# A change to a kernel

A Trainium2 kernel in raw Bass. Each change is traced through the code before it is run; then its result is given, and at the end why.

## The inputs

From the reference program:

~~~python
D_MODEL = 2048
BATCH = 1
SEQ = 512
DEPTH = 1
DEC_BATCH = 1
DEC_SEQ = 64
PAST_LEN = 128
CHUNK = 64
N_META = 16
HEAD_DIM = 64
MIX_WIDTH = D_MODEL
FOX_WIDTH = MIX_WIDTH // 2
SWA_WIDTH = MIX_WIDTH - FOX_WIDTH
N_FOX_HEADS = FOX_WIDTH // HEAD_DIM
N_SWA_HEADS = SWA_WIDTH // HEAD_DIM
N_SWA_KV = N_SWA_HEADS // 4
SWA_GROUP = N_SWA_HEADS // N_SWA_KV
SWA_KV_WIDTH = N_SWA_KV * HEAD_DIM
WINDOW = 128
WINDOW_CHUNKS = WINDOW // CHUNK
N_BUCKETS = 32
MAX_DISTANCE = 128
Q_BLOCK = 128
ALPHA = (2 * DEPTH) ** 0.25
BETA = (8 * DEPTH) ** -0.25
LN_EPS = 1e-5
NEG = -1e30
SCALE = HEAD_DIM ** -0.5
SPLIT_SIZES = (FOX_WIDTH, FOX_WIDTH, FOX_WIDTH, FOX_WIDTH, N_FOX_HEADS,
               SWA_WIDTH, SWA_KV_WIDTH, SWA_KV_WIDTH, SWA_WIDTH)
IN_COLS = sum(SPLIT_SIZES)
kernel_name = "hybrid_fox_swa_streaming_step"
_drawn_inputs = setup_inputs
def setup_inputs(seed: int = 0) -> dict:
    key = jax.random.key(seed)
    ks = jax.random.split(key, 16)
    swa_len = min(WINDOW, PAST_LEN)
    f32 = jnp.float32
    return {
        "x_prompt": jax.random.normal(ks[0], (BATCH, SEQ, D_MODEL), f32),
        "x_sample": jax.random.normal(ks[1], (DEC_BATCH, DEC_SEQ, D_MODEL), f32),
        "cache_fox_k": jax.random.normal(ks[2], (DEPTH, DEC_BATCH, PAST_LEN, N_FOX_HEADS, HEAD_DIM), f32),
        "cache_fox_v": jax.random.normal(ks[3], (DEPTH, DEC_BATCH, PAST_LEN, N_FOX_HEADS, HEAD_DIM), f32),
        "cache_fox_logf": jax.nn.log_sigmoid(2.0 + jax.random.normal(ks[4], (DEPTH, DEC_BATCH, PAST_LEN, N_FOX_HEADS), f32)),
        "cache_swa_k": jax.random.normal(ks[5], (DEPTH, DEC_BATCH, swa_len, N_SWA_KV, HEAD_DIM), f32),
        "cache_swa_v": jax.random.normal(ks[6], (DEPTH, DEC_BATCH, swa_len, N_SWA_KV, HEAD_DIM), f32),
        "meta_tokens": jax.random.normal(ks[7], (N_META, D_MODEL), f32),
        "w_in": jax.random.normal(ks[8], (DEPTH, D_MODEL, IN_COLS), f32) * D_MODEL ** -0.5,
        "b_forget": 2.0 + 0.5 * jax.random.normal(ks[9], (DEPTH, N_FOX_HEADS), f32),
        "swa_sinks": 0.5 * jax.random.normal(ks[10], (DEPTH, N_SWA_HEADS), f32),
        "rel_bias": 0.1 * jax.random.normal(ks[11], (N_BUCKETS, N_SWA_HEADS), f32),
        "w_out": jax.random.normal(ks[12], (DEPTH, MIX_WIDTH, D_MODEL), f32) * (MIX_WIDTH ** -0.5 * BETA),
        "ln_g": 1.0 + 0.05 * jax.random.normal(ks[13], (DEPTH, D_MODEL), f32),
        "ln_b": 0.02 * jax.random.normal(ks[14], (DEPTH, D_MODEL), f32),
    }
def setup_inputs(seed=0):
    import zlib
    import numpy as np
    out = dict(_drawn_inputs(seed))
    spreads = {}
    factors = {'cache_fox_k': 4.382,
     'cache_fox_v': 3.027,
     'cache_fox_logf': 8.0,
     'swa_sinks': 52.661,
     'rel_bias': 24.237,
     'ln_b': 2.793}
    for name, (base, spread) in spreads.items():
        noise = np.random.default_rng([zlib.crc32(name.encode()), seed]).standard_normal(out[name].shape)
        drawn = base * np.exp(spread * noise) if base else spread * noise
        out[name] = __import__('jax').numpy.asarray(drawn.astype(out[name].dtype))
    for name, factor in factors.items():
        out[name] = (out[name] * factor).astype(out[name].dtype)
    return out
~~~

## The kernel

This version passes the check below. Parts that the changes do not touch are left out, as marked.

~~~python
from contextlib import ExitStack
import numpy as np
import concourse.bass as bass
from concourse import mybir
F32 = mybir.dt.float32
F32R = mybir.dt.float32r
ALU = mybir.AluOpType
ACT = mybir.ActivationFunctionType
AX = mybir.AxisListType.X
P = 128
D_MODEL = 2048
SEQ, DEC_SEQ, PAST, N_META = 512, 64, 128, 16
HD, CHUNK = 64, 64
N_HEADS = 16
WINDOW = 128
N_BUCKETS, MAX_DISTANCE = 32, 128
SCALE = HD ** -0.5
# ... lines 18 to 20 left out
KO = D_MODEL // P
TOK = N_META + SEQ + DEC_SEQ
NQ = SEQ + DEC_SEQ
NEW = N_META + SEQ
C_LEN = NEW + PAST + DEC_SEQ
C_SAMPLE = NEW
FOX_PAIRS = SWA_PAIRS = N_HEADS // 2
PAIRS = FOX_PAIRS + SWA_PAIRS
KV_SETS = FOX_PAIRS + 2
PROJ_TILES = 4 * FOX_PAIRS + 2 * 2 + 2 * SWA_PAIRS
NT = D_MODEL // 512
OUT_TILES = 4 * NT
W_TILES = PROJ_TILES + OUT_TILES
W_LEN = KO * P
X_PARTS = 8
# ... lines 36 to 41 stand in the diff
UNITS = [(index, head) for index in range(5) for head in range(2)]
QTILE = [3, 2, 1, 0, 4]
V_NEW, V_CACHE = 5, 6
def t5_bucket(rel):
    half, exact = N_BUCKETS // 2, N_BUCKETS // 4
    n = abs(rel)
# ... lines 48 to 53 left out
def bias_runs():
    buckets = [t5_bucket(i - 255) for i in range(REL)]
    cuts = [0] + [i for i in range(1, REL) if buckets[i] != buckets[i - 1]] + [REL]
    return [(a, b, buckets[a]) for a, b in zip(cuts, cuts[1:])]
class Fox:
# ... lines 59 to 63 left out
    def first(u):
# ... lines 65 to 98 left out
class Stretch:
    def __init__(self, tiles, n0, own=None, pair=None, kv=None, kind=None, g=None, kvs=None,
                 turn_before=None, keep=False, first=False, final=False):
        self.tiles, self.n0, self.own, self.pair, self.kv = tiles, n0, own, pair, kv
        self.kind, self.g, self.kvs = kind, g, kvs
        self.turn_before, self.keep, self.first, self.final = turn_before, keep, first, final
# ... lines 105 to 111 left out
            score, turn, value = [[min(u + c, self.steps - 1) for u in range(10)] for c in (1, 4, 7)]
        self.score_at, self.turn_at, self.value_at = score, turn, value
        self.out_at = None if kind is None or keep else value[-1] + 2
        self.before_at = 0 if final else 2
# ... lines 116 to 126 stand in the diff
        return 6 if self.final else 4 + p % 2
    def value_bank(self, u):
        return 7 if self.final else 6 + u % 2
    def heads_bank(self, part):
        return (6 if self.final else 4) + part
def build(nc, xT, w_all, w_ff, b_f, lf_cache, k_cache, v_cache, sinks, rel, keep_k, keep_v,
          x_p, x_s, ln_g, ln_b, y_p, y_s, fkT, fvT, lf_out, skT, svT, kept_k, kept_v):
    ctx = ExitStack()
    with ctx:
        place = [(nc.sbuf_base + 63) // 64 * 64]
        def sb(name, shape, dt, at=None):
            size = int(np.prod(shape[1:])) * 4
            if at is None:
                at = place[0]
                place[0] += (size + 31) // 32 * 32
            return nc.alloc_sbuf_tensor_at(name, shape, dt, offset=at)
        def sem(name):
            return ctx.enter_context(nc.semaphore(name))
        xh = sb("xh", [P, KO, TOK], F32R)
        xl = sb("xl", [P, KO, TOK], F32R)
        w_raw_at = place[0]
        w_raw = [sb(f"w_raw{i}", [P, W_LEN], F32) for i in range(2)]
        wh = [sb(f"wh{i}", [P, W_LEN], F32R) for i in range(2)]
        wl = [sb(f"wl{i}", [P, W_LEN], F32R) for i in range(2)]
        stage_at = place[0]
        x_raw = sb("x_raw", [P, KO, TOK], F32)
        mixT = sb("mixT", [P, KO, TOK], F32, at=stage_at)
        rows = sb("rows", [P, MT, D_MODEL], F32, at=stage_at)
        attention_at = place[0] = stage_at + MT * D_MODEL * 4
        cqp = sb("cqp", [P, 5, 2], F32)
        kT = sb("kT", [P, TOK], F32)
        vT = sb("vT", [P, TOK], F32)
        qT = sb("qT", [P, NQ], F32)
        kc = sb("kc", [P, PAST], F32)
# ... lines 161 to 166 stand in the diff
        g_tmp = sb("g_tmp", [P, 2, NQ // 2], F32)
        cq = sb("cq", [P, 5, N_HEADS], F32)
        ident = sb("ident", [P, P], F32)
        causal = sb("causal", [P, P], F32)
        cT = sb("cT", [N_HEADS, C_LEN], F32)
        sink = sb("sink", [P, N_HEADS], F32)
        small = sb("small", [P, 64], F32)
        bf = sb("bf", [N_HEADS, 1], F32)
# ... lines 175 to 181 stand in the diff
        ones = cbc[0:16, 0, 0:TOK]
        lfT = kT[0:16, :]
        more_at, norm_at = attention_at, attention_at + 4 * 4 * W_LEN
        wh += [sb(f"wh{2 + i}", [P, W_LEN], F32R, at=more_at + 2 * i * 4 * W_LEN) for i in range(2)]
        wl += [sb(f"wl{2 + i}", [P, W_LEN], F32R, at=more_at + (2 * i + 1) * 4 * W_LEN) for i in range(2)]
# ... lines 187 to 190 left out
        gain = sb("gain", [P, D_MODEL], F32, at=w_raw_at)
        shift = sb("shift", [P, D_MODEL], F32, at=w_raw_at + 4 * W_LEN)
        ps = ctx.enter_context(nc.psum_tensor("ps", [P, 8, 512], F32))
        T_BANK, O_BANK = 4, 6
        c_rows = nc.dram_tensor("c_rows", [N_HEADS, C_LEN], F32, kind="Internal").ap()
# ... lines 196 to 207 stand in the diff
        bias_made, bias_stored, bias_copied = sem("bias_made"), sem("bias_stored"), sem("bias_copied")
        constants, ones_made = sem("constants"), sem("ones_made")
        row_terms_loaded = sem("row_terms_loaded")
        k_cached, v_cached = sem("k_cached"), sem("v_cached")
        k_stored, v_stored, kept_stored = sem("k_stored"), sem("v_stored"), sem("kept_stored")
        pair_terms = sem("pair_terms")
        silu_tanh = sem("silu_tanh")
        scored, score_read, masked, max_ready = sem("scored"), sem("score_read"), sem("masked"), sem("max_ready")
        max_raw, exp_done, sink_done, total_done, recip_done = (
            sem(n) for n in ("max_raw", "exp_done", "sink_done", "total_done", "recip_done"))
        turned, turned_read = sem("turned"), sem("turned_read")
        valued, value_read = sem("valued"), sem("value_read")
        heads_turned, gated = sem("heads_turned"), sem("gated")
# ... lines 221 to 229 left out
        def whole(engine, run):
# ... lines 231 to 233 left out
            for m in range(2):
                first, n0 = FOX_PAIRS + 4 * m, 4 * FOX_PAIRS + 10 * m
                run(Stretch("vgqk", n0, own=Swa, pair=first, kv=FOX_PAIRS + m, kind=Swa if m else Fox,
                            g=first - 1, kvs=FOX_PAIRS + m, turn_before=first - 2 if m else None, keep=True))
                with engine.Fori(first + 1, first + 4) as g:
                    run(Stretch("gq", 2 * g + (n0 + 2 - 2 * first), own=Swa, pair=g, kind=Swa, g=g - 1,
                                kvs=FOX_PAIRS + m + 1, turn_before=g - 2, keep=True))
            run(Stretch("", PROJ_TILES, kind=Swa, g=PAIRS - 1, kvs=KV_SETS, turn_before=PAIRS - 2, final=True))
        def span(kind_of_tile, h):
# ... lines 243 to 248 stand in the diff
                weights(PROJ_TILES + t + 1, (t + 1) % 2, r // 2, out_free(0, t + 1) if t else None)
        def out_free(nt, q, back=2):
            before, a = divmod(q - back, 4)
            return (out_summed, MT * (nt + before + 1)) if a == 3 else (out_tile_done, 3 * (nt + before) + a + 1)
# ... lines 253 to 256 left out
            return (MT + m) % 8
        def row_range(m):
            return slice(0, P) if m < 4 else slice(P - DEC_SEQ, P)
# ... lines 260 to 278 stand in the diff
                sp.dma_start(dst[:], src.partition_broadcast(P)).then_inc(norm_loaded, 16)
            for m in range(MT):
                for half in range(2):
                    c = slice(half * (D_MODEL // 2), (half + 1) * (D_MODEL // 2))
                    sp.wait_ge(normed, 2 * m + half + 1)
                    out = y_p[m * P:(m + 1) * P, c] if m < 4 else y_s[:, c]
                    sp.dma_start(out, rows[row_range(m), m, c]).then_inc(y_stored, 16)
# ... lines 286 to 294 stand in the diff
            nc.gpsimd.memset(causal[:], 0.0).then_inc(constants, 1)
            pool.wait_ge(constants, 2)
            nc.gpsimd.memset(bias[0:CHUNK, :, 3 * CHUNK:], NEG).then_inc(constants, 1)
            pool.wait_ge(constants, 3)
            nc.gpsimd.memset(bias[CHUNK:P, :, 0:CHUNK], NEG).then_inc(constants, 1)
            pool.wait_ge(constants, 4)
            nc.gpsimd.affine_select(out=ident[:], in_=ident[:], compare_op=ALU.not_equal, fill=1.0, base=0,
                                    pattern=[[-1, P]], channel_multiplier=1).then_inc(constants, 1)
            nc.gpsimd.affine_select(out=causal[:], in_=causal[:], compare_op=ALU.is_ge, fill=NEG, base=0,
                                    pattern=[[-1, P]], channel_multiplier=1).then_inc(constants, 1)
            pool.wait_ge(bias_made, 1)
            pool.dma_start(rel_rows, bias_rows).then_inc(bias_stored, 16)
            pool.wait_ge(c_ready, 3)
# ... lines 308 to 311 left out
            def load_bias(g):
                for i, (a, b, lo, hi) in enumerate(((0, CHUNK, 0, 3 * CHUNK), (CHUNK, P, CHUNK, 2 * P))):
                    base = rel_copies[bass.ds(2 * g - 2 * FOX_PAIRS, 2), a, P - 1 - a + lo:P - a + lo]
                    src = bass.AP(tensor=base.tensor, offset=base.offset,
# ... lines 316 to 361 left out
            for m in range(MT):
# ... lines 363 to 366 left out
                src = x_p[m * P:(m + 1) * P, :] if m < 4 else x_s
                pool.dma_start(rows[row_range(m), m, :], src).then_inc(rows_loaded, 16)
            for s, n in ((v_stored, KV_SETS), (k_stored, KV_SETS), (kept_stored, 2), (lf_stored, 1)):
                pool.wait_ge(s, 16 * n)
        @block.scalar
        def _(act):
# ... lines 373 to 379 stand in the diff
                nc.scalar.activation(wh[slot][:, a:a + W_LEN // 2], w_raw[raw][:, a:a + W_LEN // 2],
                                     ACT.Copy).then_inc(w_high, 1)
            def evacuate(st, k, h):
                tile, n = st.tiles[k], st.n0 + k
                act.wait_ge(projected[h], n + 1)
                first, width = span(tile, h)
                src = ps[:, st.bank(k, h), 0:width]
                if tile == "g":
                    nc.scalar.activation(g_tmp[:, h, :], src, ACT.Tanh, scale=0.5).then_inc(silu_tanh, 1)
                elif tile == "q":
                    nc.scalar.activation(qT[:, first - N_META:first - N_META + width], src, ACT.Copy,
                                         scale=SCALE).then_inc(evacuated[h], 1)
                else:
                    dst, stored = (kT, k_stored) if tile == "k" else (vT, v_stored)
                    if h == 0 and st.kind is not None:
                        act.wait_ge(stored, 16 * st.kv)
                    if h == 0 and st.first and tile == "k":
                        act.wait_ge(lf_stored, 16)
                    nc.scalar.activation(dst[:, first:first + width], src, ACT.Copy).then_inc(evacuated[h], 1)
            def probabilities(st, u):
                index, head = UNITS[u]
                tile, slot, n = QTILE[index], u % 5, 10 * st.g + u + 1
# ... lines 402 to 409 left out
            def keep_turned(st, u):
# ... lines 411 to 415 left out
                for i, piece in enumerate(st.kind.blocks(tile)):
                    p = st.kind.first(u) + i
                    act.wait_ge(turned, st.kind.base(st.g) + p + 1)
                    bank = st.turn_bank(p)
                    j = 0
                    while j < len(piece):
# ... lines 422 to 425 left out
                        src = ps[0:w, bank, j * P:k * P].rearrange("p (b q) -> p b q", q=P)[:, :, 0:q]
                        ins = nc.scalar.activation(pt[0:w, u % 2, b + j:b + k, 0:q], src, ACT.Copy)
                        j = k
                    ins.then_inc(turned_read, 1)
                    b += len(piece)
            def normalize(st, u):
                index, head = UNITS[u]
                slot, n = u % 5, 10 * st.g + u + 1
                q = P if QTILE[index] < 4 else DEC_SEQ
                act.wait_ge(valued, n)
# ... lines 436 to 448 stand in the diff
                    if r == 0 and 1 <= k <= len(st.tiles):
                        evacuate(st, k - 1, 1)
# ... lines 451 to 457 stand in the diff
                        keep_turned(st, u)
                    for u in st.at(st.value_at, s - 1):
                        normalize(st, u)
                    if st.final:
# ... lines 462 to 477 stand in the diff
            with act.Fori(1, NT - 1) as nt:
                for q in range(1, 5):
                    for half in range(2):
                        weights_high(PROJ_TILES + 4 * nt + q, q % 4, half, out_free(nt, q))
# ... lines 482 to 491 left out
        def _(dve):
            def weights_low(n, slot, half, free=None):
                dve.wait_ge(w_high, 2 * n + half + 1)
                a = slice(half * (W_LEN // 2), (half + 1) * (W_LEN // 2))
                nc.vector.tensor_tensor(wl[slot][:, a], w_raw[slot % 2][:, a], wh[slot][:, a].bitcast(F32),
                                        ALU.subtract).then_inc(w_low, 1)
            def silu(st, k, h):
                dve.wait_ge(silu_tanh, 2 * st.pair + h + 1)
                nc.vector.scalar_tensor_tensor(out=at_pair(st.pair, h * (NQ // 2), NQ // 2), in0=g_tmp[:, h, :],
                                               scalar=1.0, in1=ps[:, st.bank(k, h), 0:NQ // 2], op0=ALU.add,
                                               op1=ALU.mult).then_inc(evacuated[h], 1)
# ... lines 503 to 551 left out
            def reciprocals(st, u):
                slot, n = u % 5, 10 * st.g + u + 1
# ... lines 554 to 562 left out
                nc.vector.reciprocal(rc, t).then_inc(recip_done, 1)
            def gate_heads(st, g):
                for i, (first, width) in enumerate(((0, SEQ), (SEQ, DEC_SEQ))):
                    dve.wait_ge(heads_turned, 2 * g + i + 1)
                    m = at_pair(g, first, width)
                    nc.vector.scalar_tensor_tensor(out=m, in0=ps[:, st.heads_bank(i), 0:width], scalar=0.5, in1=m,
                                                   op0=ALU.mult, op1=ALU.mult).then_inc(gated, 1)
            def keep_values(st):
                for i, (rows_, b0, n, bank, j) in enumerate(((N_META, 0, 1, 0, 0), (P, 1, 3, 0, 1),
                                                           (P, 4, 1, 1, 0), (DEC_SEQ, 5, 1, 1, 1))):
                    dve.wait_ge(v_turned, 2 * st.kv + bank + 1)
# ... lines 574 to 579 stand in the diff
                                        ALU.subtract).then_inc(mix_low, 1)
            def run(st):
                if st.final:
# ... lines 583 to 589 stand in the diff
                    if r == 0 and 1 <= k <= len(st.tiles) and st.tiles[k - 1] == "g":
# ... lines 591 to 596 stand in the diff
                        reciprocals(st, u)
                    if st.turn_before is not None and s == st.before_at:
                        gate_heads(st, st.turn_before)
                    if s == st.out_at:
                        gate_heads(st, st.g)
                    if s == st.v_at:
                        keep_values(st)
                    if st.final:
# ... lines 605 to 658 stand in the diff
                return rows[row_range(m), m, bass.ds(nt * 512, 512)]
            def add_residual(nt, m, bank):
                dve.wait_ge(out_summed, MT * nt + m + 1)
                row = at_column_tile(m, nt)
                nc.vector.scalar_tensor_tensor(out=row, in0=row, scalar=ALPHA, in1=ps[row_range(m), bank, :],
                                               op0=ALU.mult, op1=ALU.add).then_inc(residual, 1)
# ... lines 665 to 686 left out
            for m in range(MT):
# ... lines 688 to 694 left out
                nc.vector.reciprocal(rstd[r, 1, m:m + 1], rstd[r, 0, m:m + 1]).then_inc(rstd_ready, 1)
                dve.wait_ge(norm_loaded, 32)
                halves = [slice(i * (D_MODEL // 2), (i + 1) * (D_MODEL // 2)) for i in range(2)]
                for c in halves:
                    nc.vector.scalar_tensor_tensor(out=rows[r, m, c], in0=rows[r, m, c], scalar=moments[r, m, 0:1],
                                                   in1=gain[r, c], op0=ALU.subtract,
                                                   op1=ALU.mult).then_inc(centred, 1)
                dve.wait_ge(rstd_ready, m + 1)
                for i, c in enumerate(halves):
                    dve.wait_ge(centred, 2 * m + i + 1)
                    nc.vector.scalar_tensor_tensor(out=rows[r, m, c], in0=rows[r, m, c], scalar=rstd[r, 1, m:m + 1],
                                                   in1=shift[r, c], op0=ALU.mult, op1=ALU.add).then_inc(normed, 1)
# ... lines 707 to 727 stand in the diff
                q = P if tile < 4 else DEC_SEQ
                if u == 0:
                    for h in range(2):
                        pe.wait_ge(evacuated[h], st.n0)
# ... lines 732 to 737 left out
                elif st.kind is Swa and tile:
                    first = N_META + P * (tile - 1)
# ... lines 740 to 742 left out
                for i, piece in enumerate(pieces):
# ... lines 744 to 748 left out
                    for key, at in piece:
                        ins = nc.tensor.matmul(ps[0:q, st.score_bank(p), at:at + key.shape[1]], query, key,
                                               start=True, stop=True)
                    ins.then_inc(scored, 1)
            def turn(st, u):
                index, head = UNITS[u]
# ... lines 755 to 797 left out
            def turn_values(st):
# ... lines 799 to 802 left out
                for bank, blocks in enumerate((((0, N_META), (N_META, P), (N_META + P, P), (N_META + 2 * P, P)),
                                               ((N_META + 3 * P, P), (NEW, DEC_SEQ)))):
                    for j, (first, w) in enumerate(blocks):
                        ins = nc.tensor.transpose(ps[0:w, T_BANK + bank, j * P:(j + 1) * P],
                                                  vT[:, first:first + w], ident[:])
                    ins.then_inc(v_turned, 1)
            def out_group(tile, slot, ko, m, bank):
# ... lines 810 to 812 left out
                for i, (a, b) in enumerate(((xh, wh), (xh, wl), (xl, wh))):
                    ins = nc.tensor.matmul(ps[:, bank, :], a[:, ko, q0:q0 + P], b[slot][:, w],
# ... lines 815 to 820 left out
            def out_step(s):
                for i in range(GROUPS * s, GROUPS * (s + 1)):
# ... lines 823 to 826 left out
                    if ko == 0:
                        if m < 2:
                            pe.wait_ge(evacuated[m], PROJ_TILES)
                        else:
                            pe.wait_ge(score_read if m < 4 else turned_read, Swa.base(PAIRS - 1))
                    ins = out_group(t, t % 2, ko, m, m)
                    if ko == KO - 1:
                        ins.then_inc(out_summed, 1)
# ... lines 835 to 841 stand in the diff
                    for u in st.at(st.turn_at, s):
                        turn(st, u)
                    for u in st.at(st.score_at, s):
                        score(st, u)
                    if st.turn_before is not None and s == st.before_at:
                        turn_heads(st, st.turn_before)
                    if s == st.out_at:
                        turn_heads(st, st.g)
                    if s == st.v_at:
# ... lines 851 to 875 stand in the diff
                    q = ko // 4
                    out_chunk_waits(4 * nt + q, ko)
                    for m in range(MT):
                        if ko == 0:
                            pe.wait_ge(residual, MT * (nt - 1) + m + 1)
                        ins = out_group(4 * nt + q, q, ko, m, m)
                        if ko == KO - 1:
                            ins.then_inc(out_summed, 1)
                        elif ko % 4 == 3 and m == MT - 1:
                            ins.then_inc(out_tile_done, 1)
            for m in range(MT):
                if last_bank(m) < MT:
                    pe.wait_ge(residual, MT * (NT - 2) + last_bank(m) + 1)
                for ko in range(KO):
                    if m == 0:
                        out_chunk_waits(4 * (NT - 1) + ko // 4, ko)
                    ins = out_group(4 * (NT - 1) + ko // 4, ko // 4, ko, m, last_bank(m))
# ... lines 893 to 898 left out
def kernel(x_prompt, x_sample, cache_fox_k, cache_fox_v, cache_fox_logf, cache_swa_k, cache_swa_v,
# ... lines 900 to 903 left out
    width = N_HEADS * HD
    kv_width = width // 4
    start = np.cumsum([0, width, width, width, width, N_HEADS, width, kv_width, kv_width])
    fq, fk, fv, fg, ff, sq, sk, sv, sg = start
# ... lines 908 to 925 left out
    w_all = np.concatenate([w_proj.reshape(PROJ_TILES, P, W_LEN), w_o.reshape(OUT_TILES, P, W_LEN)])
# ... lines 927 to 929 left out
    def cached_keys(c):
        return c.transpose(1, 2, 0).reshape(-1, P, PAST)
    def cached_values(c):
        return c.reshape(PAST, -1, P).transpose(1, 0, 2)
# ... lines 934 to 940 stand in the diff
        "v_cache": np.concatenate([cached_values(fv_c), cached_values(sv_c)]),
        "sinks": np.asarray(swa_sinks)[0][swa],
        "rel": np.asarray(rel_bias)[:, swa].T,
        "keep_k": sk_c[DEC_SEQ:].reshape(PAST - DEC_SEQ, kv_width),
        "keep_v": sv_c[DEC_SEQ:].reshape(PAST - DEC_SEQ, kv_width),
# ... lines 946 to 956 left out
    ins, args = {}, {}
    for name, a in arrays.items():
        ins[f"in_{name}"] = np.ascontiguousarray(a)
        args[name] = nc.dram_tensor(f"in_{name}", a.shape, F32, kind="ExternalInput").ap()
    for name, shape in outputs.items():
        args[name] = nc.dram_tensor(f"out_{name}", shape, F32, kind="ExternalOutput").ap()
# ... lines 963 to 979 left out
~~~

## The check

Each version is built for the chip and then run in the instruction-level simulator with its race detector on. The run must end, and the outputs must be finite and agree with the reference within bounds. A version can fail by a data race, a semaphore race, a deadlock, NaN or inf, wrong values, a read of memory that it has not written, or a refusal by the build. The simulator fills memory that was never written with NaN and refuses most reads of bytes that still belong to an earlier tile.

## Change 1, to the kernel above

~~~diff
--- before.py
+++ after.py
@@ -36,6 +36,7 @@
 MT = 5
 REL = 384
 STEPS = 8
+GATES_AT = (2 * STEPS + 1, 2 * STEPS + 4, 2 * STEPS + 6, 3 * STEPS + 4)
 GROUPS = 4
 OUT_STEPS = KO * MT // GROUPS
 TILE_STEPS = OUT_STEPS // 4
@@ -116,11 +117,12 @@
         self.v_at = None
         if "v" in tiles:
             self.v_at = value[-1] + 3 if kind else 20
+        self.begin = 2 * STEPS if first else 0
         self.end = max(self.steps, (self.out_at or 0) + 1)
     def at(self, plan, s):
         return [u for u in range(10) if self.kind and plan[u] == s]
     def bank(self, k, h):
-        return h
+        return 2 + h if self.first and k == 1 else h
     def score_bank(self, p):
         return 5 if self.final else 2 + p % 2
     def turn_bank(self, p):
@@ -161,6 +163,7 @@
         v_nat = sb("v_nat", [P, 7, P], F32)
         tb = sb("tb", [P, 5, TOK], F32)
         pt = sb("pt", [P, 2, 5, P], F32)
+        cbc_at = place[0]
         cbc = sb("cbc", [P, 2, C_LEN], F32)
         bias = sb("bias", [P, 2, 2 * P], F32)
         o_nat = sb("o_nat", [P, 5, P], F32)
@@ -175,7 +178,8 @@
         assert place[0] <= nc.sbuf_usable_end, place[0]
         neg_max, total, recip = small[:, 0:5], small[:, 8:13], small[:, 16:21]
         sink_exp, sink_pair, neg_sink = small[:, 24:29], small[:, 32:34], small[:, 34:36]
-        wff = o_nat[:, 0:2, :].rearrange("p a b -> p (a b)")
+        wff_parts = sb("wff_parts", [P, KO, 3, N_HEADS], F32R, at=cbc_at + C_LEN * 4)
+        wff = o_nat[:, 0:2, :].rearrange("p a (b c) -> p (a b) c", c=N_HEADS)
         bias_rows, relT, lfc = pt[0:16, 0, 0:3, :], pt[0:16, 1, 0, 0:32], pt[0:16, 1, 1, :]
         bias_rows = bias_rows.rearrange("p a b -> p (a b)")
         z, e, u1, wk, az = (tb[0:16, i, :] for i in range(5))
@@ -196,12 +200,14 @@
         rel_rows = nc.dram_tensor("rel_rows", [N_HEADS, REL], F32, kind="Internal").ap()
         rel_copies = nc.dram_tensor("rel_copies", [N_HEADS, P, REL], F32, kind="Internal").ap()
         x_loaded = [sem(f"x_loaded{i}") for i in range(X_PARTS)]
-        small_loaded = sem("small_loaded")
+        wff_loaded, small_loaded = sem("wff_loaded"), sem("small_loaded")
+        wff_high, wff_low = sem("wff_high"), sem("wff_low")
         w_loaded = [sem("w_loaded0"), sem("w_loaded1")]
         x_high, x_low = sem("x_high"), sem("x_low")
         w_high, w_low = sem("w_high"), sem("w_low")
         projected = [sem("projected0"), sem("projected1")]
         evacuated = [sem("evacuated0"), sem("evacuated1")]
+        gates_joined = sem("gates_joined")
         gates_summed, gate_step, gate_exp = sem("gates_summed"), sem("gate_step"), sem("gate_exp")
         c_ready, c_stored, cq_turned, cq_ready = (sem(n) for n in ("c_ready", "c_stored", "cq_turned", "cq_ready"))
         lf_stored = sem("lf_stored")
@@ -243,6 +249,12 @@
             if kind_of_tile in "kv":
                 return h * (TOK // 2), TOK // 2
             return N_META + h * (NQ // 2), NQ // 2
+        opening = [("x", 0), ("w", 0), ("w", 1), ("x", 1), ("x", 2), ("x", 3), ("w", 2), ("w", 3)]
+        opening += [("x", i) for i in range(4, X_PARTS)]
+        def x_part(i):
+            return slice(i * KO // X_PARTS, (i + 1) * KO // X_PARTS)
+        def w_part(i):
+            return i % 2, slice(i // 2 * (W_LEN // 2), (i // 2 + 1) * (W_LEN // 2))
         def out_split(weights, s):
             t, r = divmod(s, TILE_STEPS)
             if r in (1, 3):
@@ -260,19 +272,27 @@
         block = ctx.enter_context(nc.Block())
         @block.sync
         def _(sp):
-            step = KO // X_PARTS
-            for i in range(X_PARTS):
-                sp.dma_start(x_raw[:, i * step:(i + 1) * step, :],
-                             xT[:, i * step:(i + 1) * step, :]).then_inc(x_loaded[i], 16)
-                if i == 3:
-                    sp.dma_start(w_raw[0][:], w_all[0]).then_inc(w_loaded[0], 16)
-            sp.dma_start(w_raw[1][:], w_all[1]).then_inc(w_loaded[1], 16)
-            with sp.Fori(1, W_TILES // 2) as j:
-                for i in range(2):
-                    sp.wait_ge(w_high, 4 * j + 2 * i - 2)
-                    sp.wait_ge(w_low, 4 * j + 2 * i - 2)
-                    sp.dma_start(w_raw[i][:], w_all[bass.ds(2 * j + i, 1)].rearrange("a p n -> p (a n)")
-                                 ).then_inc(w_loaded[i], 16)
+            sp.dma_start(wff, w_ff).then_inc(wff_loaded, 16)
+            for what, i in opening:
+                if what == "x":
+                    sp.dma_start(x_raw[:, x_part(i), :], xT[:, x_part(i), :]).then_inc(x_loaded[i], 16)
+                else:
+                    slot, a = w_part(i)
+                    sp.dma_start(w_raw[slot][:, a], w_all[slot, :, a]).then_inc(w_loaded[slot], 16)
+                if what == "x" and i == 1:
+                    for dst, src in ((bf[:], b_f), (lfc, lf_cache), (relT, rel),
+                                     (sink[:], sinks.partition_broadcast(P))):
+                        sp.dma_start(dst, src).then_inc(small_loaded, 16)
+            def load_weights(n, slot, halves):
+                sp.wait_ge(w_high, halves)
+                sp.wait_ge(w_low, halves)
+                sp.dma_start(w_raw[slot][:], w_all[bass.ds(n, 1)].rearrange("a p n -> p (a n)")
+                             ).then_inc(w_loaded[slot], 16)
+            load_weights(2, 0, 3)
+            with sp.Fori(1, W_TILES // 2 - 1) as j:
+                load_weights(2 * j + 1, 1, 4 * j)
+                load_weights(2 * j + 2, 0, 4 * j + 2)
+            load_weights(W_TILES - 1, 1, 2 * W_TILES - 4)
             for i, (dst, src) in enumerate(((gain, ln_g), (shift, ln_b))):
                 sp.wait_ge(w_high, 2 * (W_TILES - 1 + i))
                 sp.wait_ge(w_low, 2 * (W_TILES - 1 + i))
@@ -286,9 +306,6 @@
             sp.wait_ge(y_stored, 2 * 16 * MT)
         @block.gpsimd
         def _(pool):
-            for dst, src in ((wff, w_ff), (bf[:], b_f), (lfc, lf_cache), (relT, rel),
-                             (sink[:], sinks.partition_broadcast(P))):
-                pool.dma_start(dst, src).then_inc(small_loaded, 16)
             pool.dma_start(kept_k, keep_k).then_inc(kept_stored, 16)
             pool.dma_start(kept_v, keep_v).then_inc(kept_stored, 16)
             nc.gpsimd.memset(ident[:], 0.0).then_inc(constants, 1)
@@ -373,7 +390,7 @@
             def weights_high(n, slot, half, free=None):
                 raw = slot % 2
                 if half == 0:
-                    act.wait_ge(w_loaded[raw], 8 * (n - raw) + 16)
+                    act.wait_ge(w_loaded[raw], 8 * (n - raw) + 32)
                     if free is not None:
                         act.wait_ge(*free)
                 a = half * (W_LEN // 2)
@@ -436,13 +453,45 @@
                 act.wait_ge(recip_done, n)
                 nc.scalar.activation(o_nat[0:q, index, HD * head:HD * head + HD], ps[0:q, st.value_bank(u), 0:HD],
                                      ACT.Copy, scale=recip[0:q, slot:slot + 1]).then_inc(value_read, 1)
+            def opening_splits(st):
+                act.wait_ge(wff_loaded, 16)
+                nc.scalar.activation(wff_parts[:, :, 0, :], wff, ACT.Copy).then_inc(wff_high, 1)
+                nc.scalar.activation(wff_parts[:, :, 1, :], wff, ACT.Copy).then_inc(wff_high, 1)
+                for what, i in opening:
+                    if what == "x":
+                        act.wait_ge(x_loaded[i], 16)
+                        nc.scalar.activation(xh[:, x_part(i), :], x_raw[:, x_part(i), :], ACT.Copy
+                                             ).then_inc(x_high, 1)
+                    else:
+                        slot, a = w_part(i)
+                        act.wait_ge(w_loaded[slot], 16 * (i // 2) + 16)
+                        nc.scalar.activation(wh[slot][:, a], w_raw[slot][:, a], ACT.Copy).then_inc(w_high, 1)
+                weights_high(2, 0, 0, (projected[1], 1))
+                evacuate(st, 0, 0)
+                evacuate(st, 0, 1)
+                weights_high(2, 0, 1)
+                evacuate(st, 1, 0)
+            def gates(s):
+                if s == GATES_AT[0]:
+                    act.wait_ge(gates_summed, 1)
+                    for h in range(2):
+                        half = slice(h * (TOK // 2), (h + 1) * (TOK // 2))
+                        ins = nc.scalar.activation(e[:, half], ps[32:48, O_BANK + h, 0:TOK // 2], ACT.Copy)
+                    ins.then_inc(gates_joined, 1)
+                    act.wait_ge(gate_step, 2)
+                    nc.scalar.activation(e, az, ACT.Exp, scale=-1.0).then_inc(gate_exp, 1)
+                elif s == GATES_AT[1]:
+                    act.wait_ge(gate_step, 3)
+                    nc.scalar.activation(az, u1, ACT.Ln).then_inc(gate_exp, 1)
             def mixed_high(ko):
                 act.wait_ge(gated, 2 * ko + 2)
                 nc.scalar.activation(xh[:, ko, 0:NQ], mixT[:, ko, 0:NQ], ACT.Copy).then_inc(mix_high, 1)
             def run(st):
                 if st.final:
                     mixed_high(0)
-                for s in range(st.end + 1):
+                if st.first:
+                    opening_splits(st)
+                for s in range(st.begin, st.end + 1):
                     k, r = divmod(s, STEPS)
                     if r == 4 and k < len(st.tiles):
                         evacuate(st, k, 0)
@@ -451,7 +500,9 @@
                     if k < len(st.tiles) and r in (1, 4):
                         n = st.n0 + k
                         weights_high(n + 1, (k + 1) % 2, r // 4,
-                                     None if st.first and k == 0 else (projected[1], n))
+                                     (projected[1], n))
+                    if st.first and s in GATES_AT:
+                        gates(s)
                     for u in st.at(st.score_at, s - 1):
                         probabilities(st, u)
                     for u in st.at(st.turn_at, s - 1):
@@ -462,16 +513,6 @@
                         out_split(weights_high, s)
                         for ko in mixed_at(s):
                             mixed_high(ko)
-            for i in range(X_PARTS):
-                part = slice(i * KO // X_PARTS, (i + 1) * KO // X_PARTS)
-                act.wait_ge(x_loaded[i], 16)
-                nc.scalar.activation(xh[:, part, :], x_raw[:, part, :], ACT.Copy).then_inc(x_high, 1)
-            for half in range(2):
-                weights_high(0, 0, half)
-            act.wait_ge(gate_step, 2)
-            nc.scalar.activation(e, az, ACT.Exp, scale=-1.0).then_inc(gate_exp, 1)
-            act.wait_ge(gate_step, 3)
-            nc.scalar.activation(az, u1, ACT.Ln).then_inc(gate_exp, 1)
             whole(act, run)
             act.wait_ge(k_stored, 16 * KV_SETS)
             act.wait_ge(v_stored, 16 * KV_SETS)
@@ -574,6 +615,75 @@
                     nc.vector.tensor_copy(v_nat[0:rows_, b0:b0 + n, :],
                                           ps[0:rows_, T_BANK + bank, j * P:(j + n) * P]
                                           .rearrange("p (b q) -> p b q", q=P)).then_inc(v_ready, 1)
+            def bias_table():
+                for a, b, bucket in bias_runs():
+                    ins = nc.vector.tensor_copy(bias_rows[:, a:b],
+                                                relT[:, bucket:bucket + 1].broadcast_to([16, b - a]))
+                ins.then_inc(bias_made, 1)
+            def opening_splits(st):
+                nc.vector.memset(ones, 1.0).then_inc(ones_made, 1)
+                dve.wait_ge(wff_high, 2)
+                nc.vector.tensor_tensor(wff_parts[:, :, 2, :], wff, wff_parts[:, :, 0, :].bitcast(F32),
+                                        ALU.subtract).then_inc(wff_low, 1)
+                for what, i in opening:
+                    if what == "x":
+                        dve.wait_ge(x_high, i + 1)
+                        nc.vector.tensor_tensor(xl[:, x_part(i), :], x_raw[:, x_part(i), :],
+                                                xh[:, x_part(i), :].bitcast(F32), ALU.subtract).then_inc(x_low, 1)
+                    else:
+                        slot, a = w_part(i)
+                        dve.wait_ge(w_high, i + 1)
+                        nc.vector.tensor_tensor(wl[slot][:, a], w_raw[slot][:, a], wh[slot][:, a].bitcast(F32),
+                                                ALU.subtract).then_inc(w_low, 1)
+                weights_low(2, 0, 0)
+                weights_low(2, 0, 1)
+                silu(st, 1, 0)
+            def gates(s):
+                if s == GATES_AT[0]:
+                    dve.wait_ge(gates_joined, 1)
+                    dve.wait_ge(small_loaded, 4 * 16)
+                    for h in range(2):
+                        half = slice(h * (TOK // 2), (h + 1) * (TOK // 2))
+                        ins = nc.vector.scalar_tensor_tensor(
+                            out=z[:, half], in0=ps[0:16, O_BANK + h, 0:TOK // 2], scalar=bf[:], in1=e[:, half],
+                            op0=ALU.add, op1=ALU.add)
+                    ins.then_inc(gate_step, 1)
+                    dve.wait_ge(gate_step, 1)
+                    nc.vector.scalar_tensor_tensor(out=az, in0=z, scalar=-1.0, in1=z, op0=ALU.mult,
+                                                   op1=ALU.max).then_inc(gate_step, 1)
+                    dve.wait_ge(gate_exp, 1)
+                    nc.vector.tensor_scalar(u1, e, 1.0, None, ALU.add).then_inc(gate_step, 1)
+                    dve.wait_ge(gate_step, 3)
+                    nc.vector.tensor_scalar(wk, u1, -1.0, 1e-30, ALU.add, ALU.max).then_inc(gate_step, 1)
+                    dve.wait_ge(gate_step, 4)
+                    nc.vector.reciprocal(wk, wk).then_inc(gate_step, 1)
+                elif s == GATES_AT[1]:
+                    dve.wait_ge(gate_step, 5)
+                    nc.vector.tensor_tensor(wk, wk, e, ALU.mult).then_inc(gate_step, 1)
+                    dve.wait_ge(gate_step, 6)
+                    dve.wait_ge(gate_exp, 2)
+                    nc.vector.tensor_tensor(wk, wk, az, ALU.mult).then_inc(gate_step, 1)
+                    dve.wait_ge(gate_step, 7)
+                    nc.vector.scalar_tensor_tensor(out=lfT, in0=z, scalar=0.0, in1=wk, op0=ALU.min,
+                                                   op1=ALU.subtract).then_inc(gate_step, 1)
+                    dve.wait_ge(gate_step, 8)
+                    dve.wait_ge(ones_made, 1)
+                    for i, (out, src, start) in enumerate((
+                            (cT[:, 0:NEW], lfT[:, 0:NEW], 0.0), (cT[:, NEW:NEW + PAST], lfc, 0.0),
+                            (cT[:, NEW + PAST:], lfT[:, NEW:], cT[:, NEW + PAST - 1:NEW + PAST]))):
+                        if i == 2:
+                            dve.wait_ge(c_ready, 2)
+                        n = out.shape[1]
+                        nc.vector.tensor_tensor_scan(out, ones[:, 0:n], src, start, ALU.mult,
+                                                     ALU.add).then_inc(c_ready, 1)
+                elif s == GATES_AT[2]:
+                    bias_table()
+                else:
+                    dve.wait_ge(cq_turned, 1)
+                    nc.vector.tensor_copy(cq[:, 0:4, :], ps[:, O_BANK, 0:64].rearrange("p (a b) -> p a b", b=16)
+                                          ).then_inc(cq_ready, 1)
+                    nc.vector.tensor_copy(cq[0:DEC_SEQ, 4, :], ps[0:DEC_SEQ, O_BANK, 64:80]).then_inc(cq_ready, 1)
+                    dve.wait_ge(cq_ready, 2)
             def mixed_low(ko):
                 dve.wait_ge(mix_high, ko + 1)
                 nc.vector.tensor_tensor(xl[:, ko, 0:NQ], mixT[:, ko, 0:NQ], xh[:, ko, 0:NQ].bitcast(F32),
@@ -583,7 +693,9 @@
                     mixed_low(0)
                 if st.kind:
                     pair_constants(st)
-                for s in range(st.end + 1):
+                if st.first:
+                    opening_splits(st)
+                for s in range(st.begin, st.end + 1):
                     k, r = divmod(s, STEPS)
                     if r == 4 and k < len(st.tiles) and st.tiles[k] == "g":
                         silu(st, k, 0)
@@ -591,6 +703,8 @@
                         silu(st, k - 1, 1)
                     if k < len(st.tiles) and r in (1, 4):
                         weights_low(st.n0 + k + 1, (k + 1) % 2, r // 4)
+                    if st.first and s in GATES_AT:
+                        gates(s)
                     for u in st.at(st.score_at, s):
                         scores(st, u)
                     for u in st.at(st.score_at, s - 2):
@@ -605,54 +719,6 @@
                         out_split(weights_low, s)
                         for ko in mixed_at(s):
                             mixed_low(ko)
-            dve.wait_ge(small_loaded, 5 * 16)
-            for a, b, bucket in bias_runs():
-                ins = nc.vector.tensor_copy(bias_rows[:, a:b], relT[:, bucket:bucket + 1].broadcast_to([16, b - a]))
-            ins.then_inc(bias_made, 1)
-            nc.vector.memset(ones, 1.0).then_inc(ones_made, 1)
-            for i in range(X_PARTS):
-                part = slice(i * KO // X_PARTS, (i + 1) * KO // X_PARTS)
-                dve.wait_ge(x_high, i + 1)
-                nc.vector.tensor_tensor(xl[:, part, :], x_raw[:, part, :], xh[:, part, :].bitcast(F32),
-                                        ALU.subtract).then_inc(x_low, 1)
-            for half in range(2):
-                weights_low(0, 0, half)
-            dve.wait_ge(gates_summed, 1)
-            for h in range(2):
-                half = slice(h * (TOK // 2), (h + 1) * (TOK // 2))
-                ins = nc.vector.tensor_scalar(z[:, half], ps[0:16, O_BANK + h, 0:TOK // 2], bf[:], None, ALU.add)
-            ins.then_inc(gate_step, 1)
-            dve.wait_ge(gate_step, 1)
-            nc.vector.scalar_tensor_tensor(out=az, in0=z, scalar=-1.0, in1=z, op0=ALU.mult,
-                                           op1=ALU.max).then_inc(gate_step, 1)
-            dve.wait_ge(gate_exp, 1)
-            nc.vector.tensor_scalar(u1, e, 1.0, None, ALU.add).then_inc(gate_step, 1)
-            dve.wait_ge(gate_step, 3)
-            nc.vector.tensor_scalar(wk, u1, -1.0, 1e-30, ALU.add, ALU.max).then_inc(gate_step, 1)
-            dve.wait_ge(gate_step, 4)
-            nc.vector.reciprocal(wk, wk).then_inc(gate_step, 1)
-            dve.wait_ge(gate_step, 5)
-            nc.vector.tensor_tensor(wk, wk, e, ALU.mult).then_inc(gate_step, 1)
-            dve.wait_ge(gate_step, 6)
-            dve.wait_ge(gate_exp, 2)
-            nc.vector.tensor_tensor(wk, wk, az, ALU.mult).then_inc(gate_step, 1)
-            dve.wait_ge(gate_step, 7)
-            nc.vector.scalar_tensor_tensor(out=lfT, in0=z, scalar=0.0, in1=wk, op0=ALU.min,
-                                           op1=ALU.subtract).then_inc(gate_step, 1)
-            dve.wait_ge(gate_step, 8)
-            dve.wait_ge(ones_made, 1)
-            for i, (out, src, start) in enumerate((
-                    (cT[:, 0:NEW], lfT[:, 0:NEW], 0.0), (cT[:, NEW:NEW + PAST], lfc, 0.0),
-                    (cT[:, NEW + PAST:], lfT[:, NEW:], cT[:, NEW + PAST - 1:NEW + PAST]))):
-                if i == 2:
-                    dve.wait_ge(c_ready, 2)
-                n = out.shape[1]
-                nc.vector.tensor_tensor_scan(out, ones[:, 0:n], src, start, ALU.mult, ALU.add).then_inc(c_ready, 1)
-            dve.wait_ge(cq_turned, 1)
-            nc.vector.tensor_copy(cq[:, 0:4, :], ps[:, O_BANK, 0:64].rearrange("p (a b) -> p a b", b=16)
-                                  ).then_inc(cq_ready, 1)
-            nc.vector.tensor_copy(cq[0:DEC_SEQ, 4, :], ps[0:DEC_SEQ, O_BANK, 64:80]).then_inc(cq_ready, 1)
-            dve.wait_ge(cq_ready, 2)
             whole(dve, run)
             nc.vector.memset(eps[:], LN_EPS).then_inc(eps_ready, 1)
             def at_column_tile(m, nt):
@@ -707,21 +773,53 @@
         @block.tensor
         def _(pe):
             def project(st, k, h, quarter):
-                n, slot = st.n0 + k, k % 2
-                first, width = span(st.tiles[k], h)
-                if quarter == 0 and not (st.first and k == 0):
-                    pe.wait_ge(evacuated[h], n)
+                n = st.n0 + k
+                if quarter == 0:
+                    pe.wait_ge(evacuated[h], 1 if st.first and k == 2 else n)
                 if h == 0 and quarter % 2 == 0:
                     pe.wait_ge(w_low, 2 * n + quarter // 2 + 1)
-                for ko in range(4 * quarter, 4 * quarter + 4):
-                    if st.first and k == 0 and h == 0 and ko % 2 == 0:
-                        pe.wait_ge(x_low, ko // 2 + 1)
+                products(st, k, h, range(4 * quarter, 4 * quarter + 4))
+            def products(st, k, h, chunks):
+                first, width = span(st.tiles[k], h)
+                for ko in chunks:
                     w = slice(ko * P, (ko + 1) * P)
                     for i, (a, b) in enumerate(((wh, xh), (wh, xl), (wl, xh))):
-                        ins = nc.tensor.matmul(ps[:, st.bank(k, h), 0:width], a[slot][:, w], b[:, ko, first:first + width],
+                        ins = nc.tensor.matmul(ps[:, st.bank(k, h), 0:width], a[k % 2][:, w],
+                                               b[:, ko, first:first + width],
                                                start=(ko == 0 and i == 0), stop=(ko == KO - 1 and i == 2))
-                if quarter == 3:
-                    ins.then_inc(projected[h], 1)
+                    if ko == KO - 1:
+                        ins.then_inc(projected[h], 1)
+            def opening_products(st):
+                pe.wait_ge(wff_low, 1)
+                for i in range(X_PARTS):
+                    pe.wait_ge(x_low, i + 1)
+                    chunks = range(x_part(i).start, x_part(i).stop)
+                    for ko in chunks:
+                        w = wff_parts[:, ko, :, :].rearrange("p a b -> p (a b)")
+                        for h in range(2):
+                            half = slice(h * (TOK // 2), (h + 1) * (TOK // 2))
+                            for x in (xh, xl):
+                                ins = nc.tensor.matmul(ps[0:48, O_BANK + h, 0:TOK // 2], w, x[:, ko, half],
+                                                       start=(ko == 0 and x is xh), stop=(ko == KO - 1 and x is xl))
+                    if i == X_PARTS - 1:
+                        ins.then_inc(gates_summed, 1)
+                    for k in range(2):
+                        if i % 4 == 0:
+                            pe.wait_ge(w_low, 2 * (i // 4) + k + 1)
+                        if k == 0 or i < X_PARTS - 2:
+                            for h in range(2):
+                                products(st, k, h, chunks)
+                for h in range(2):
+                    products(st, 1, h, range(x_part(X_PARTS - 2).start, KO))
+            def turn_gates():
+                pe.wait_ge(c_ready, 3)
+                pe.wait_ge(constants, 6)
+                for index in range(5):
+                    tile = QTILE[index]
+                    first, q = (N_META + P * tile, P) if tile < 4 else (NEW + PAST, DEC_SEQ)
+                    ins = nc.tensor.transpose(ps[0:q, O_BANK, 16 * index:16 * index + 16], cT[:, first:first + q],
+                                              ident[0:16, 0:16])
+                ins.then_inc(cq_turned, 1)
             def score(st, u):
                 index, head = UNITS[u]
                 tile, r = QTILE[index], slice(HD * head, HD * head + HD)
@@ -835,7 +933,9 @@
                     elif ko % 4 == 3 and m == MT - 1:
                         ins.then_inc(out_tile_done, 1)
             def run(st):
-                for s in range(st.end):
+                if st.first:
+                    opening_products(st)
+                for s in range(st.begin, st.end):
                     k, r = divmod(s, STEPS)
                     for u in st.at(st.value_at, s):
                         values(st, u)
@@ -851,25 +951,10 @@
                         turn_values(st)
                     if k < len(st.tiles):
                         project(st, k, r // 4, r % 4)
+                    if st.first and s == GATES_AT[3]:
+                        turn_gates()
                     if st.final:
                         out_step(s)
-            pe.wait_ge(small_loaded, 5 * 16)
-            for ko in range(KO):
-                if ko % (KO // X_PARTS) == 0:
-                    pe.wait_ge(x_loaded[ko * X_PARTS // KO], 16)
-                for h in range(2):
-                    ins = nc.tensor.matmul(ps[0:16, O_BANK + h, 0:TOK // 2], wff[:, ko * 16:(ko + 1) * 16],
-                                           x_raw[:, ko, h * (TOK // 2):(h + 1) * (TOK // 2)],
-                                           start=(ko == 0), stop=(ko == KO - 1))
-            ins.then_inc(gates_summed, 1)
-            pe.wait_ge(c_ready, 3)
-            pe.wait_ge(constants, 6)
-            for index in range(5):
-                tile = QTILE[index]
-                first, q = (N_META + P * tile, P) if tile < 4 else (NEW + PAST, DEC_SEQ)
-                ins = nc.tensor.transpose(ps[0:q, O_BANK, 16 * index:16 * index + 16], cT[:, first:first + q],
-                                          ident[0:16, 0:16])
-            ins.then_inc(cq_turned, 1)
             whole(pe, run)
             with pe.Fori(1, NT - 1) as nt:
                 for ko in range(KO):
@@ -934,7 +1019,7 @@
     arrays = {
         "xT": x.T.reshape(KO, P, TOK).transpose(1, 0, 2),
         "w_all": w_all,
-        "w_ff": w[:, ff:ff + N_HEADS].reshape(KO, P, N_HEADS).transpose(1, 0, 2).reshape(P, KO * N_HEADS),
+        "w_ff": w[:, ff:ff + N_HEADS].reshape(KO, P, N_HEADS).transpose(1, 0, 2),
         "b_f": np.asarray(b_forget).reshape(N_HEADS, 1),
         "lf_cache": np.asarray(cache_fox_logf)[0, 0].T,
         "k_cache": np.concatenate([cached_keys(fk_c), cached_keys(sk_c)]),
~~~

### Trace

1. The hunks in order.
- GATES_AT = (17, 20, 22, 28).
- `Stretch.begin` is 16 for the first stretch, and `bank` gives banks 2 and 3 to its tile 1.
- `cbc_at` records the offset of `cbc`. `wff_parts` [128, 16, 3, 16] F32R is placed at `cbc_at + C_LEN * 4`, and `wff` becomes a 3-D view of `o_nat`.
- New semaphores: `wff_loaded`, `wff_high`, `wff_low`, `gates_joined`.
- `opening`, `x_part` and `w_part` interleave the loads of x and of half weight tiles.
- Sync gets the small loads, the half loads and `load_weights`. Pool loses its small loads.
- ACT: the `w_loaded` threshold rises by 16, with new `opening_splits` and `gates`.
- DVE: the gate block moves to steps 17 to 28, with `bias_table`, and `opening_splits` is new.
- PE: `project`, `products`, `opening_products` and `turn_gates`. The gate product now writes 48 partitions of banks 6 and 7.
- Host: `w_ff` stays 3-D.

2. Sync thresholds. Tile order in the opening is w0 (slot 0, half a), w1 (slot 1, a), w2 (slot 0, b), w3 (slot 1, b).
- Slot 0 is free after three split halves: `load_weights(2, 0, 3)` fits.
- For j=1, tile 3 needs 4 halves and tile 4 needs 6: `4 * j` and `4 * j + 2`.
- W_TILES = 52+16 = 68. The loop ends at j=32 with tiles 65 and 66. Tile 67 waits for 132 = `2 * W_TILES - 4`.
- ACT's threshold for tile 2 is 8*2+32 = 48, which is two half loads plus one whole. Tile 3 gives 8*2+32 = 48 on slot 1. These counts agree.

3. Are the half loads of one slot told apart? Sync issues w0 and w2 without a wait between them, both `.then_inc(w_loaded[0], 16)`. ACT waits `16 * (i // 2) + 16`, which is 16 for w0. The DMA page of the Trainium skill says two DMAs in flight on one semaphore can fill each other's count, so 16 may be reached by parts of both. On the chip that wait is unsound. Whether the simulator lets early increments of w2 meet it depends on its DMA model, so this stays a possible semaphore race.

4. Split counters. The opening gives `w_high` 1 to 4, and tile 2 gives 5 and 6. DVE's `weights_low(2, 0, 0)` waits for 2*2+1 = 5, then 6. `x_high` and `x_low` go 1 to 8 in part order. PE at i=0 waits `w_low` 1 and 2; at i=4 it waits 3 and 4. These hold. ACT reaches w2 after x3, in the same order as DVE, so no cycle appears.

5. PE opening. For k=0 every chunk of both halves is multiplied, and `projected[0]` and `projected[1]` reach 1 at ko=15. For k=1, parts 0 to 5 cover ko 0 to 11, and the closing loop covers 12 to 15. Banks 0, 1, 2, 3, 6 and 7 each hold one open group, so no `first_mm` clears another group's bits. `wh[0]` is rewritten after `projected[1]` is 1, when tile 0 is finished. Tile 2 waits `evacuated[h]` at least 1 for banks 0 and 1. Tile 3 waits for 3.

6. Gate operands. `w` is 48 columns, being high, high again (middle part, 16 to 31) and low (32 to 47). ACT reads `ps[32:48]`, which starts on a quadrant. DVE then reads `ps[0:16]` and `e` in SBUF, so only one tensor input comes from PSUM. Partitions 0 to 15 hold high·(xh+xl) and 32 to 47 hold low·(xh+xl), so the sum is right.

7. Gate waits. At s=17 ACT joins, DVE adds `bf` after `small_loaded` 64 (four loads), and `gate_step` reaches 2, then ACT exponentiates. At s=20 the remaining steps and `c_ready` 3 follow. `bias_made` comes at 22. Pool waits `bias_made` before `c_ready`, and ACT needs `lf_stored` only at s=28. PE turns at 28 and DVE waits `cq_turned` at 28. No circular wait shows in the printed lines.

8. Does silu write over `x_raw`? `mixT` shares `stage_at`. DVE reaches `silu(st, 1, 0)` after its last x subtraction, which itself waited for `x_high` 8. `silu` then waits for `silu_tanh` 1, which ACT raises after `projected[0]` 2, and PE raises that after its wait for `x_low` 8: both readers are done, so this closes.

9. Does `wff_parts` fit in row 1 of `cbc`? NEW = 528 and C_LEN = 528+128+64 = 720. Row 0 takes 2880 bytes and row 1 another 2880, so `cbc` is 5760 bytes, a multiple of 32. `bias` therefore starts at `cbc_at + 5760`. `wff_parts` needs 16*3*16*4 = 3072 bytes and runs from `cbc_at + 2880` to `cbc_at + 5952`. It passes the end of `cbc` by 192 bytes. Those are the first 48 floats of `bias[:, 0, :]`, and they hold `wff_parts[:, 15, :, :]`, all three parts of ko=15. `ones` lies in row 0 and is not touched.

10. Who else touches those 192 bytes early? Pool runs `nc.gpsimd.memset(bias[CHUNK:P, :, 0:CHUNK], NEG)`. It covers partitions 64 to 127, columns 0 to 63 of both heads, so it includes columns 0 to 47 of head 0. Its only wait is `pool.wait_ge(constants, 3)`, satisfied by Pool's own memsets. The other memset starts at column 192 and misses them.
ACT writes the same bytes in `activation(wff_parts[:, :, 0, :], ...)` and the line for part 1, after `wff_loaded` 16. DVE writes part 2 after `wff_high` 2. PE reads all three at ko=15 after `wff_low` 1. None of ACT, DVE or PE waits on `constants` before that; PE's `constants` 6 comes in `turn_gates`, long after. Pool waits on none of `wff_high`, `wff_low`, `gates_summed` before the memset. The overview page of the Trainium skill says engines run independently and are ordered only through semaphores, so nothing orders Pool's write with ACT's write.

11. What would the values be? If the memset lands first, as its short queue suggests, ACT and DVE replace NEG by weight values in partitions 64 to 127, columns 0 to 47. The visible `load_bias` ranges for partitions CHUNK to P start at column CHUNK, so they do not restore NEG, and the mask for older keys would be lost for head 0 of the SWA pairs. If the memset lands late, ko=15 of the gate product becomes enormous. Either order damages values, but the unordered pair of writes is met first, at the first gate-weight split.

12. Weighing. The Pool memset against ACT's `wff_parts` copy overlaps on every schedule with no semaphore between them, and it occurs right at the start. The shared `w_loaded` count comes later and depends on the DMA model. Wrong SWA values would show only at the end. The forecast is a data race in SBUF between the bias mask and the last chunk of `wff_parts`.

Verdict before the run: it fails with a data race (chance of passing: 3 in 100).

### Result

The version failed with a data race.

~~~text
RaceCondition: Single-core race (core 0)
WRITE(wff_parts_79) without proper synchronization with prior op WRITE(bias_69) which is Pool instruction #10, but this WRITE is only synchronized with Pool instructions through #4.
Prior Instruction I-183 :  PL Memset wait:S[constants]>=3 out=[dt.float32@bias_69_set+32768:[[512, 64], [256, 2], [1, 64]]] mode=Const constant=4048155338  update:S[constants]++1
Current Instruction I-392 : ACT Activation wait:S[wff_loaded]>=16 out=[dt.float32r@wff_parts_79_set:[[768, 128], [48, 16], [1, 16]]] in=[dt.float32@o_nat_70_set:[[640, 128], [1, 256]], 0, 1, 0] func=ActivationFunctionType.Copy  update:S[wff_high]++1
~~~

## Trying a fix

Step 10 found it: Pool's `bias_69` memset, gated by `constants` 3, and ACT's `wff_parts_79` copy, gated by `wff_loaded` 16, share step 9's 192 bytes. `cbc_at + TOK * 4` keeps `wff_parts` between `ones` and `bias`. Step 3's shared `w_loaded` count is split as well.

~~~diff
--- before.py
+++ after.py
@@ -179,5 +179,5 @@
         neg_max, total, recip = small[:, 0:5], small[:, 8:13], small[:, 16:21]
         sink_exp, sink_pair, neg_sink = small[:, 24:29], small[:, 32:34], small[:, 34:36]
-        wff_parts = sb("wff_parts", [P, KO, 3, N_HEADS], F32R, at=cbc_at + C_LEN * 4)
+        wff_parts = sb("wff_parts", [P, KO, 3, N_HEADS], F32R, at=cbc_at + TOK * 4)
         wff = o_nat[:, 0:2, :].rearrange("p a (b c) -> p (a b) c", c=N_HEADS)
         bias_rows, relT, lfc = pt[0:16, 0, 0:3, :], pt[0:16, 1, 0, 0:32], pt[0:16, 1, 1, :]
@@ -203,4 +203,5 @@
         wff_loaded, small_loaded = sem("wff_loaded"), sem("small_loaded")
         wff_high, wff_low = sem("wff_high"), sem("wff_low")
+        w_opened = [sem("w_opened0"), sem("w_opened1")]
         w_loaded = [sem("w_loaded0"), sem("w_loaded1")]
         x_high, x_low = sem("x_high"), sem("x_low")
@@ -279,5 +280,6 @@
                 else:
                     slot, a = w_part(i)
-                    sp.dma_start(w_raw[slot][:, a], w_all[slot, :, a]).then_inc(w_loaded[slot], 16)
+                    landed = (w_opened, w_loaded)[i // 2][slot]
+                    sp.dma_start(w_raw[slot][:, a], w_all[slot, :, a]).then_inc(landed, 16)
                 if what == "x" and i == 1:
                     for dst, src in ((bf[:], b_f), (lfc, lf_cache), (relT, rel),
@@ -391,5 +393,5 @@
                 raw = slot % 2
                 if half == 0:
-                    act.wait_ge(w_loaded[raw], 8 * (n - raw) + 32)
+                    act.wait_ge(w_loaded[raw], 8 * (n - raw) + 16)
                     if free is not None:
                         act.wait_ge(*free)
@@ -465,5 +467,5 @@
                     else:
                         slot, a = w_part(i)
-                        act.wait_ge(w_loaded[slot], 16 * (i // 2) + 16)
+                        act.wait_ge((w_opened, w_loaded)[i // 2][slot], 16)
                         nc.scalar.activation(wh[slot][:, a], w_raw[slot][:, a], ACT.Copy).then_inc(w_high, 1)
                 weights_high(2, 0, 0, (projected[1], 1))
~~~

`ones` ends at byte 2368 of `cbc`; `wff_parts` then ends at 5440, below 5760 where `bias` starts, so Pool's memset no longer meets it. `w_loaded` now receives one half load per slot, then whole tiles: 32 for tiles 2 and 3, which the lowered threshold gives. The main risks are the left-out `cbc` loads, which should follow `c_ready` 3, and a hidden fault in the moved gate steps. A pass is more likely than not. Chance of passing: 76 in 100.

The patched version failed with a data race.

~~~text
RaceCondition: Single-core race (core 0)
READ(ident_73) without proper synchronization with prior op WRITE(ident_73) which is Pool instruction #12, but this READ is only synchronized with Pool instructions through #4.
Prior Instruction I-185 :  PL TensorScalarAffineSelect out=[dt.float32@ident_73_set:[[128, 128], [1, 128]]] in=[R[Pool_val_1065353216_186], dt.float32@ident_73_set:[[128, 128], [1, 128]]] base=0 pattern=[[-1, 128]] channel_multiplier=1 compare_op=AluOpType.not_equal fill_value=nan  update:S[constants]++1
Current Instruction I-3473 :  PE Matmult wait:S[evacuated1]>=1 out=[dt.float32@ps_set+2048:[[4096, 16], [1, 128]]] in=[dt.float32@ident_73_set:[[128, 128], [1, 128]], dt.float32@vT_62_set:[[592, 128], [1, 16]]] start_tensor_calc=True stop_tensor_calc=True is_transpose=True tile_size=(128, 32) tile_position=(0, 0) 
~~~

### A second try, on top of the first

The first fault is gone and another that it hid now shows. The WRITE is Pool #12, the `affine_select` on `ident`, the fifth `constants` increment. The READ is PE's transpose of `vT` in `turn_values`: its output is 16 partitions at byte 2048 of a PSUM row 4096 floats long, and its own wait is `evacuated1` at 1. `v_at` is 20, but the change moved PE's only printed `constants` wait into `turn_gates`, reached at step `GATES_AT[3]` = 28. Before, it stood ahead of `whole(pe, run)`. The repair must order the `affine_select` on `ident` before PE's first use of `ident`. Waiting for 6 after `opening_products` covers `turn_values` and `turn_gates` alike, with no Pool wait ahead of it that needs PE. The wait in `turn_gates` then adds nothing and moves there.

~~~diff
--- before.py
+++ after.py
@@ -816,5 +816,4 @@
             def turn_gates():
                 pe.wait_ge(c_ready, 3)
-                pe.wait_ge(constants, 6)
                 for index in range(5):
                     tile = QTILE[index]
@@ -938,4 +937,5 @@
                 if st.first:
                     opening_products(st)
+                    pe.wait_ge(constants, 6)
                 for s in range(st.begin, st.end):
                     k, r = divmod(s, STEPS)
~~~

Pool's six `constants` increments precede its wait on `bias_made`, so PE cannot block them, and every later read of `ident` by PE follows the wait. The opening products never use `ident`. The first try's edits let the run reach step 20. What remains is another ordering lost when the gate block moved, such as a reuse of `pt`, `tb` or `cbc` resting on left-out lines. That weighs less than the closed fault. Chance of passing: 77 in 100.

The patched version passed the check.

The run confirms the patched version in the simulator; it was not run on a chip. The patch cures both reported races and gives up nothing of the change beyond PE passing `constants` 6 before step 16, where step 20 first needs it. Splitting `w_loaded` was not tested alone. "at byte 2048" is false: the offset counts elements, so it is bank 4, `T_BANK`, byte 8192. The first forecast's order for the `cbc` loads rests on left-out lines.

## Why change 1 failed

Two messages decide the case. The first asks for a semaphore path between two engines' writes of the same bytes, and the overview page of the Trainium skill agrees that engines synchronise only through semaphores. Before the change the gate weights lay only in `o_nat`, clear of `bias`. A chip could be harmed, depending on the order: with the memset first, weight parts replace the mask; with it between the splits and PE's read, ko=15 is multiplied from NEG.

The second message applies the same rule to a write and a later read: one wait by the reader covers all that its engine issues after it, so a wait moved later leaves the reads in between uncovered unless something else orders them. PE's wait for `constants` 6 at its start used to protect `turn_values`. On a chip the transposes would be harmed only if Pool had not finished `ident` by step 20.

The trace in hindsight. The forecast of the first fault was right. Steps 9 and 10 decided it.

Step 11 is false in "Either order damages values". A memset landing after PE's last ko=15 read would leave both the product and the mask right, so the harm depends on the order.

The trace missed the second fault. Step 10 notes that PE's `constants` 6 now comes in `turn_gates`, but no step asks which reads of `ident` come before it; `v_at` = 20 against `GATES_AT[3]` = 28 would have shown `turn_values`. Step 7's lack of a cycle rests partly on left-out lines.

Step 3's fault, two loads in flight on one `w_loaded[slot]`, is real: the second load's increments are ordered neither after the wait for 16 nor after the first load's increments. No run tested it: the first stopped on another race, and both tries had it mended. The patched version counts the first half of each slot on `w_opened`, and the second half is alone in flight on `w_loaded`.

To carry over. When a tile is placed by hand over part of another, add start offset and byte size and compare with the host's end. For the host, and for the neighbour if it spills, list every read and write of the shared bytes in that window and what orders each one. When a block of code is moved later, list each wait inside it and find every access between the old place and the new one that relied on that wait.
